# A change to a kernel

A Trainium2 kernel in raw Bass. Each change is traced through the code before it is run; then its result is given, and at the end why.

## The inputs

From the reference program:

~~~python
D_MODEL = 1024
BATCH = 1
SEQ = 512
DEPTH = 2
DEC_BATCH = 8
DEC_SEQ = 8
PAST_LEN = 1024
PAGE_SIZE = 128
D_A = D_MODEL // 2
CONV_W = 3
HD_B = 64
D_B = D_MODEL // 2
H_B = D_B // HD_B
R_W = 64
R_A = 64
R_G = 128
N_SHIFT = 3 * D_B + R_W + R_A + R_G
LNX_EPS = 64e-5
H_C = 4
DH_C = 64
Q_W = 2 * H_C * DH_C
K_W = 2 * H_C * DH_C
D_C = H_C * 2 * DH_C
SUBLN_EPS = 1e-5
Q_BLOCK = 128
N_IN = 3 * D_A + N_SHIFT + Q_W + K_W + D_C + 3 * D_MODEL
D_FF = 2816
NORM_EPS = 1e-6
kernel_name = 'hybrid_conv_rwkv7_diffattn_decoder_step'
~~~

The reference program's inputs, by name, type and shape:

~~~text
x_prompt: float32 [1, 512, 1024]
x_sample: float32 [8, 8, 1024]
cache_k: float32 [2, 80, 128, 8, 64]
cache_v: float32 [2, 80, 128, 4, 128]
state_wkv: float32 [2, 8, 8, 64, 64]
state_shift: float32 [2, 8, 1792]
state_conv: float32 [2, 8, 2, 512]
page_table: int32 [8, 8]
ffn1_norm: float32 [2, 1024]
ffn1_w_gate: float32 [2, 1024, 2816]
ffn1_w_up: float32 [2, 1024, 2816]
ffn1_w_down: float32 [2, 2816, 1024]
mix_norm: float32 [2, 1024]
w_in: float32 [2, 1024, 7936]
conv_w: float32 [2, 3, 512]
tm_mu: float32 [2, 1792]
w_up_w: float32 [2, 64, 512]
w0: float32 [2, 512]
a_up_w: float32 [2, 64, 512]
a0: float32 [2, 512]
g_up_w: float32 [2, 128, 512]
k_k: float32 [2, 512]
k_a: float32 [2, 512]
r_k: float32 [2, 8, 64]
lnx_w: float32 [2, 512]
lnx_b: float32 [2, 512]
lam_q1: float32 [2, 64]
lam_k1: float32 [2, 64]
lam_q2: float32 [2, 64]
lam_k2: float32 [2, 64]
subln_w: float32 [2, 128]
w_branch_a: float32 [2, 512, 1024]
w_branch_b: float32 [2, 512, 1024]
w_branch_c: float32 [2, 512, 1024]
w_out: float32 [2, 1024, 1024]
ffn2_norm: float32 [2, 1024]
ffn2_w_gate: float32 [2, 1024, 2816]
ffn2_w_up: float32 [2, 1024, 2816]
ffn2_w_down: float32 [2, 2816, 1024]
final_norm: float32 [1024]
~~~

## The kernel

This version passes the check below. Parts that the changes do not touch are left out, as marked.

~~~python
import math
from contextlib import ExitStack
import numpy as np
import concourse.bass as bass
from concourse import mybir
F32 = mybir.dt.float32
F32R = mybir.dt.float32r
I32 = mybir.dt.int32
ALU = mybir.AluOpType
ACT = mybir.ActivationFunctionType
AX = mybir.AxisListType
ds = bass.ds
P = 128
L = 2
D = 1024
KD = D // P
# ... lines 17 to 19 left out
ORDER = (0, 4, 1, 5, 2, 6, 3, 7)
TP, NB, TS = 512, 8, 8
NS = NB * TS
NT = TP + NS
NH = NT // 2
# ... lines 25 to 81 left out
    first = np.where(tt < TP, tt % W == 0, tt % TS == 0)
# ... lines 83 to 91 left out
class Steps:
    def __init__(self, sem, stage, book, new):
        self.sem, self.stage, self.book, self.new = sem, stage, book, new
        self.n, self.per, self.it, self.start = 0, 0, None, 0
        self.credit = book.get((stage, "per"), 0)
    def loop(self, it):
        if self.it is None:
# ... lines 99 to 105 left out
    def did(self, ins, name=None):
        ins.then_inc(self.sem, 1)
        self.n += 1
        if name is not None:
            assert self.new.get((self.stage, name), self.n) == self.n, (self.stage, name)
            self.new[(self.stage, name)] = self.n
    def own(self, eng):
        v = self.credit + self.n
        if self.it is not None:
# ... lines 115 to 118 left out
    def at(self, name):
        return self.credit + self.book.get((self.stage, name), 1)
    def wait(self, eng, name, it=0):
# ... lines 122 to 126 left out
class Weights:
    def __init__(self, core, steps, given):
        self.core = core
        self.A, self.V, self.Q = steps
# ... lines 131 to 134 left out
        self.freed = [None] * 5
# ... lines 136 to 138 left out
    def load(self, j, src):
        self.landed[j] += 1
        self.loads.append((j, src, self.freed[j]))
# ... lines 142 to 145 left out
    def plain(self, key, src):
# ... lines 147 to 149 left out
        self.freed[j] = f"lo{key}"
        self.block(key, self.core.raw_block[j][:, 0:src.shape[1], :], j, count)
    def send(self, sp, upto):
        core = self.core
        for n in range(self.sent, upto):
            j, src, free = self.loads[n]
            if n >= self.given:
                if free is not None:
# ... lines 158 to 160 left out
    def high(self, act):
# ... lines 162 to 166 left out
        if j is not None:
            act.wait_ge(self.core.block_in[j], count)
        if made is not None:
# ... lines 170 to 186 left out
class Sevens:
    def __init__(self, core, weights, steps, tag, before):
        self.core, self.weights, self.tag, self.before = core, weights, tag, before
        self.A, self.V, self.Q, self.G = steps
        self.at = {}
    def pair(self, p, parity, left, right, plain=False):
        w, raw = self.weights, self.core.raw_block
        j22 = 3 + parity
        n11 = w.load(0, left[:, 0:4, :])
        n22 = w.load(j22, right[:, 4:8, :])
        n12 = w.load(1, right[:, 0:4, :])
        n21 = w.load(2, left[:, 4:8, :])
# ... lines 199 to 205 stand in the diff
        n11, n12, n21, n22, j22 = self.at[p]
        key = f"{name}_{p}"
        if name == "B11":
            w.block(key, core.raw_block[0][:], 0, n11)
        elif name == "B12":
            w.block(key, core.raw_block[1][:], 1, n12)
        elif name == "B21":
            w.block(key, core.raw_block[2][:], 2, n21)
        elif name == "B22":
            w.block(key, core.raw_block[j22][:], j22, n22)
        elif name == "T1":
            w.block(key, core.raw_block[1][:], made=f"t1_{p}")
# ... lines 218 to 221 left out
        else:
            w.block(key, core.t2[:], made=f"t4_{p}")
    def blocks(self, first, count):
        for p in range(first, first + count):
            self.block(p, "B11")
            if p > first:
                self.block(p - 1, "T4")
                self.block(p - 1, "B22")
            for name in ("B21", "T2", "T1", "T3"):
                self.block(p, name)
    def plain_blocks(self, p):
        for name in ("B11", "B12", "B21", "B22"):
# ... lines 234 to 237 left out
    def sums_t31(self, dve, p):
        core, V = self.core, self.V
        n11, n12, n21, n22, j22 = self.at[p]
        raw = core.raw_block
        dve.wait_ge(core.block_in[1], n12)
        dve.wait_ge(core.block_in[j22], n22)
        if self.before_it(p) is not None:
            dve.wait_ge(V.sem, V.at(f"loT3_{self.before_it(p)}"))
        V.did(dve.tensor_tensor(core.t3[:], raw[j22][:], raw[1][:], ALU.subtract), f"t3_{p}")
        dve.wait_ge(core.block_in[0], n11)
        V.did(dve.tensor_tensor(raw[1][:], raw[1][:], raw[0][:], ALU.subtract), f"t1_{p}")
    def sum_t2(self, dve, p):
        core, V = self.core, self.V
        j22 = self.at[p][4]
        if self.before_it(p) is not None:
            dve.wait_ge(V.sem, V.at(f"loT4_{self.before_it(p)}"))
        dve.wait_ge(V.sem, V.at(f"t1_{p}"))
        V.did(dve.tensor_tensor(core.t2[:], core.raw_block[1][:], core.raw_block[j22][:], ALU.subtract), f"t2_{p}")
    def open_pair(self, dve, p):
        self.sums_t31(dve, p)
        self.sum_t2(dve, p)
    def scalar_first(self, act):
        for _ in range(2):
            self.weights.high(act)
    def vector_first(self, dve):
        for _ in range(2):
            self.weights.low(dve)
    def sum_t4(self, dve, p):
        core, V = self.core, self.V
        dve.wait_ge(core.block_in[2], self.at[p][2])
        dve.wait_ge(V.sem, V.at(f"loT2_{p}"))
        V.did(dve.tensor_tensor(core.t2[:], core.t2[:], core.raw_block[2][:], ALU.add), f"t4_{p}")
    def left(self, name):
        core = self.core
        if name[0] == "A":
            c0, t = 4 * (name[2] == "2"), slice(NH * (name[1] == "2"), NH * (name[1] == "2") + NH)
# ... lines 274 to 276 left out
    def product(self, pe, p, name, left, out, start, ready=None):
        core = self.core
        pe.wait_ge(self.V.sem, self.V.at(f"lo{name}_{p}"))
        w_hi, w_lo = self.weights.pieces(f"{name}_{p}")
        operand = self.left(left)
        for c in range(4):
            if ready is not None:
# ... lines 284 to 289 left out
    def y(self, p):
        return self.core.E[1][:, p % 2, 0:NH]
    def x(self):
        return self.core.D[0][:, 0, 0:NH]
    def z(self):
        return self.core.D[0][:, 1, 0:NH]
    def p4(self, pe, p):
        pe.wait_ge(self.A.sem, self.A.at(f"u3_{p}"))
        self.product(pe, p, "T4", "A22", self.y(p), False)
    def p3(self, pe, p):
        pe.wait_ge(self.V.sem, self.V.at(f"c22_{p}"))
# ... lines 301 to 312 stand in the diff
            for c in range(4):
                if not given:
                    pe.wait_ge(V.sem, V.at(f"{tag}lo{c0 + c}"))
                for half in range(2):
                    t, o = slice(half * NH, half * NH + NH), out[:, half, 0:NH]
                    pe.matmul(o, w_hi[:, c, :], core.h_hi[:, c0 + c, t], start=(c0 + c == 0), stop=False)
                    pe.matmul(o, w_hi[:, c, :], core.h_lo[:, c0 + c, t], start=False, stop=False)
                    mm = pe.matmul(o, w_lo[:, c, :], core.h_hi[:, c0 + c, t], start=False, stop=(c0 + c == KD - 1))
            self.Q.did(mm, f"used{name}_{p}")
# ... lines 322 to 328 stand in the diff
            self.p4(pe, p - 1)
            self.p3(pe, p - 1)
            pe.wait_ge(V.sem, V.at(f"g1_{p - 1}"))
        else:
            pe.wait_ge(V.sem, V.at(before))
        self.product(pe, p, "B21", "A12", self.x(), True)
        pe.wait_ge(self.A.sem, self.A.at(f"s1_{p}"))
        self.product(pe, p, "T2", "S2", self.y(p), False,
                     (lambda c: pe.wait_ge(V.sem, V.at(f"{tag}slo{c}"))) if second else None)
# ... lines 338 to 342 left out
    def plain_act(self, act, carried, tables):
        core, tag, ahead = self.core, self.tag, lambda: self.weights.high(act)
        if not carried:
            ahead()
            vec = self.own_vec
            for q in range(4):
# ... lines 349 to 389 stand in the diff
            act.wait_ge(self.V.sem, self.V.at(f"g1_{p - 1}"))
        self.A.did(act.activation(self.s1[:], self.y(p), ACT.Copy), f"s1_{p}")
    def copy_u2(self, act, p):
# ... lines 393 to 400 left out
    def c22(self, dve, p, out):
        dve.wait_ge(self.A.sem, self.A.at(f"u3_{p}"))
        dve.wait_ge(self.Q.sem, self.Q.at(f"usedT1_{p}"))
        self.V.did(dve.tensor_tensor(out, self.z(), self.u3[:], ALU.add), f"c22_{p}")
    def c12(self, dve, p, out):
        dve.wait_ge(self.A.sem, self.A.at(f"u2_{p}"))
        dve.wait_ge(self.Q.sem, self.Q.at(f"usedB22_{p}"))
        self.V.did(dve.tensor_tensor(out, self.z(), self.u2[:], ALU.add), f"c12_{p}")
    def g1(self, dve, p, out):
        dve.wait_ge(self.A.sem, self.A.at(f"s1_{p}"))
        dve.wait_ge(self.Q.sem, self.Q.at(f"usedB21_{p}"))
        self.V.did(dve.tensor_tensor(out, self.x(), self.s1[:], ALU.add), f"g1_{p}")
    def g2(self, dve, p, out):
        dve.wait_ge(self.Q.sem, self.Q.at(f"usedT4_{p}"))
        self.V.did(dve.tensor_tensor(out, self.y(p), self.core.rstd[:, NH:NT], ALU.mult), f"g2_{p}")
class FeedForward(Sevens):
    def __init__(self, core, l, which, weights, steps, first, tag, next_tag, before, next_vec, last=False, own_vec=None):
        super().__init__(core, weights, steps, tag, before)
        self.l, self.first, self.next_tag, self.next_vec, self.last = l, first, next_tag, next_vec, last
# ... lines 420 to 424 left out
        self.s1, self.u2, self.u3 = (tile(n, [P, NH]) for n in ("s1", "u2", "u3"))
        self.gate = [tile(f"gate{i}", [P, NT]) for i in range(2)]
        self.sil, self.up, self.prod = (tile(n, [P, NT]) for n in ("sil", "up", "prod"))
# ... lines 428 to 432 left out
        for h in range(2):
# ... lines 434 to 440 left out
            for j, c in enumerate(ORDER):
                for b, (lo, hi) in enumerate(self.parts):
                    weights.plain(self.down(h, j, b), wd[:, h * HF + lo:h * HF + hi, cols(c)])
                    if j == b == 0:
# ... lines 445 to 451 stand in the diff
        self.weights.send(sp, self.sends)
    def down_block(self, pe, h, j, b):
        out = self.core.D[1 - j % 2]
        lo, hi = self.parts[b]
        key = self.down(h, j, b)
        V = self.V
        if b == 0:
            if j >= 2:
                pe.wait_ge(V.sem, V.at(f"ev{self.tag}{h}_{j - 2}"))
            elif j == 1:
                pe.wait_ge(V.sem, V.at(f"c12_{self.first + h * HF + HF - 1}"))
            elif h == 1:
                pe.wait_ge(V.sem, V.at(f"ev{self.tag}0_{KD - 2}"))
        pe.wait_ge(V.sem, V.at(f"lo{key}"))
        w_hi, w_lo = self.weights.pieces(key)
        for c in range(lo, hi):
            if j == 0:
                pe.wait_ge(V.sem, V.at(f"{self.tag}a{h}_{c}"))
            for half in range(2):
                t, o = slice(half * NH, half * NH + NH), out[:, half, 0:NH]
# ... lines 472 to 475 left out
    def tensor(self, pe):
        core = self.core
        for h in range(2):
            p0 = self.first + h * HF
            for q in range(HF):
                if h == q == 0:
                    self.plain_pair(pe, p0, self.tag == "given")
                else:
                    self.turn(pe, p0 + q, f"ev{self.tag}0_{KD - 1}" if q == 0 else f"c12_{p0}" if (h, q) == (0, 1) else "pair")
# ... lines 485 to 490 left out
    def silu(self, act, p):
        act.wait_ge(self.V.sem, self.V.at(f"g2_{p}"))
        if p > self.first:
            act.wait_ge(self.V.sem, self.V.at(f"prod_{p - 1}"))
        self.A.did(act.activation(self.sil[:], self.gate[p % 2][:], ACT.Silu), f"silu_{p}")
# ... lines 496 to 499 left out
    def scalar(self, act, carried):
        core, ahead = self.core, lambda: self.weights.high(act)
        for h in range(2):
            p0 = self.first + h * HF
            for q in range(HF):
                p = p0 + q
                if h == q == 0:
                    self.plain_act(act, carried, "silu_and_others")
# ... lines 508 to 530 left out
            for j in range(KD):
                for b in range(3):
# ... lines 533 to 539 left out
                    if h == 1 and b == 2 and j >= 3 and j % 2 and not self.last:
                        core.sums_hi(act, j // 2 - 1, self.A, self.G, self.next_tag)
        ahead()
        self.end_act(act, KD - 1)
    def end_act(self, act, j):
        core, c = self.core, ORDER[j]
        act.wait_ge(self.V.sem, self.V.at(f"ev{self.tag}1_{j}"))
# ... lines 547 to 549 left out
    def times_up(self, dve, h, q):
# ... lines 551 to 555 left out
        self.V.did(dve.tensor_tensor(self.prod[:], self.up[:], self.sil[:], ALU.mult), f"prod_{p}")
# ... lines 557 to 561 left out
    def add_down(self, dve, h, j):
        core = self.core
        dve.wait_ge(self.Q.sem, self.Q.at(f"used{self.down(h, j, 2)}"))
        xs = core.x[:, ORDER[j], :].rearrange("p (b t) -> p b t", b=2)
        self.V.did(dve.scalar_tensor_tensor(xs, core.D[1 - j % 2][:, :, 0:NH], 0.5, xs, ALU.mult, ALU.add),
                   f"ev{self.tag}{h}_{j}")
    def vector(self, dve, carried, follow):
        core, V, ahead = self.core, self.V, lambda: self.weights.low(dve)
        r = core.rstd
        one, two = (slice(0, NH), slice(NH, NT))
        for h in range(2):
            p0 = self.first + h * HF
            for q in range(HF):
# ... lines 575 to 581 stand in the diff
                    ahead()
                    self.c22(dve, p - 1, self.up[:, two])
                    self.sum_t2(dve, p)
                    ahead()
                    self.g2(dve, p - 1, last_gate[:, two])
                    ahead()
# ... lines 588 to 593 stand in the diff
                ahead()
                dve.wait_ge(V.sem, V.at(f"g1_{p}"))
                V.did(dve.tensor_tensor(gate[:, one], gate[:, one], r[:, one], ALU.mult), f"g1r_{p}")
                ahead()
# ... lines 598 to 603 left out
            self.c22(dve, p, self.up[:, two])
            ahead()
            self.g2(dve, p, self.gate[p % 2][:, two])
            ahead()
            self.c12(dve, p, self.up[:, one])
            for j in range(KD):
                for b in range(3):
# ... lines 611 to 614 left out
                    if (j, b) == (KD - 1, 2) and h == 0:
                        self.open_pair(dve, p + 1)
# ... lines 617 to 622 left out
                    if h == 1 and j and b == 2:
                        core.tail_acc(dve, j - 1, self.A, V, self.next_tag)
                        if j >= 3 and j % 2 and not self.last:
                            core.sums_lo(dve, j // 2 - 1, self.A, V, self.next_tag)
# ... lines 627 to 633 left out
    def pool(self, pool, carried):
        core = self.core
        if not carried:
            for q in range(4):
                core.sums(pool, q, self.A, self.G, self.tag)
        for p in range(self.first, self.first + 2 * HF):
# ... lines 640 to 642 left out
            self.G.did(pool.tensor_tensor(self.sil[:], self.sil[:], core.rstd[:], ALU.mult), f"gr_{p}")
# ... lines 644 to 646 left out
class Project(Sevens):
    def __init__(self, core, l, runs, dest, weights, steps, first, tag, before, spills):
        super().__init__(core, weights, steps, tag, before)
        self.l, self.first, self.dest, self.spills, self.next_tag = l, first, dest, spills, None
        tile = core.region(f"project{l}", core.r0)
        self.s1, self.u2, self.u3 = (tile(n, [P, NH]) for n in ("s1", "u2", "u3"))
# ... lines 653 to 655 left out
        for q in range(self.pairs):
            left, right = (win[:, :, c * P:(c + 1) * P] for c in tiles[2 * q:2 * q + 2])
            self.pair(first + q, q % 2, left, right, q == 0)
# ... lines 659 to 661 left out
        self.block(first + self.pairs - 1, "B22")
        self.sends = len(weights.loads)
    def sync(self, sp):
        core, V = self.core, self.V
# ... lines 666 to 670 left out
        sp.wait_ge(V.sem, V.at(f"loB22_{last}"))
        sp.wait_ge(V.sem, V.at(f"loT1_{last}"))
# ... lines 673 to 683 left out
    def scalar(self, act, carried):
        ahead = lambda: self.weights.high(act)
        self.plain_act(act, carried, None)
# ... lines 687 to 702 left out
    def tile(self, p, s):
        return self.dest[:, 2 * (p - self.first) + s, :]
    def vector(self, dve, carried, follow):
        V, ahead = self.V, lambda: self.weights.low(dve)
        r = self.core.rstd
        one, two = (slice(0, NH), slice(NH, NT))
# ... lines 709 to 715 stand in the diff
                self.sums_t31(dve, p)
                ahead()
                self.c22(dve, p - 1, self.tile(p - 1, 1)[:, two])
                self.sum_t2(dve, p)
                ahead()
                self.g2(dve, p - 1, self.tile(p - 1, 0)[:, two])
                ahead()
# ... lines 723 to 728 stand in the diff
            ahead()
            dve.wait_ge(V.sem, V.at(f"g1_{p}"))
            scale(p, 0, one)
            ahead()
# ... lines 733 to 736 left out
        self.c22(dve, p, self.tile(p, 1)[:, two])
        self.g2(dve, p, self.tile(p, 0)[:, two])
# ... lines 739 to 741 left out
    def pool(self, pool, carried):
        pass
class Merge:
    def __init__(self, core, l, y, y_hi, y_lo, m_hi, m_lo, tile, weights, steps, next_tag, next_vec):
        self.core, self.l, self.weights = core, l, weights
        self.y, self.y_hi, self.y_lo, self.m_hi, self.m_lo = y, y_hi, y_lo, m_hi, m_lo
        self.A, self.V, self.Q, self.G = steps
        self.gates = [tile(f"gate{i}", [P, 3, NT]) for i in range(3)]
# ... lines 750 to 755 left out
        for n in range(self.branches):
            weights.plain(f"br{n}", wb[n % 3][:, :, n // 3 * P:(n // 3 + 1) * P])
            self.sends.append(len(weights.loads))
        for j, c in enumerate(ORDER):
# ... lines 760 to 766 stand in the diff
        for n in range(self.branches):
            self.weights.send(sp, self.sends[n])
            for c in {2: (0,), 3: (1, 2)}.get(n, ()):
                self.gates_for(sp, c)
# ... lines 771 to 773 left out
    def products(self, pe, key, hi, lo, out, first, last, ready):
        pe.wait_ge(self.V.sem, self.V.at(f"lo{key}"))
        w_hi, w_lo = self.weights.pieces(key)
        for c in range(4):
            if ready is not None:
                ready(c)
            for half in range(2):
                t, o = slice(half * NH, half * NH + NH), out[:, half, 0:NH]
                pe.matmul(o, w_hi[:, c, :], hi[:, c, t], start=(first and c == 0), stop=False)
                pe.matmul(o, w_hi[:, c, :], lo[:, c, t], start=False, stop=False)
                mm = pe.matmul(o, w_lo[:, c, :], hi[:, c, t], start=False, stop=(last and c == 3))
        self.Q.did(mm, f"used{key}")
    def tensor(self, pe):
        core, V = self.core, self.V
        for n in range(self.branches):
# ... lines 789 to 801 stand in the diff
        ahead = lambda: self.weights.high(act)
        def open_gates(c):
            act.wait_ge(core.gates_in[c % 3], 16 * (c // 3) + 16)
            A.did(act.activation(self.gates[c % 3][:], self.gates[c % 3][:], ACT.Sigmoid), f"open{c}")
        open_gates(0)
        for n in range(self.branches):
            ahead()
            if n % 3 == 2:
                c = n // 3
                act.wait_ge(V.sem, V.at(f"acc{c}"))
                A.did(act.activation(self.m_hi[:, c, :], self.acc[:], ACT.Copy), f"mhi{c}")
# ... lines 813 to 816 left out
        for j in range(KD):
            for b in range(2):
# ... lines 819 to 821 left out
                if b == 1 and j >= 3 and j % 2:
                    core.sums_hi(act, j // 2 - 1, A, self.G, self.next_tag)
        ahead()
        self.end_act(act, KD - 1)
    def end_act(self, act, j):
        core, c = self.core, ORDER[j]
        act.wait_ge(self.V.sem, self.V.at(f"evm{j}"))
# ... lines 829 to 831 left out
        core = self.core
        rows = core.gates_d.rearrange("p (b c) t -> p b c t", b=3)
        act.dma_start(self.gates[c % 3][:], rows[:, :, c, :]).then_inc(core.gates_in[c % 3], 16)
    def scalar_first(self, act):
        for _ in range(2):
            self.weights.high(act)
        for i in range(CB):
            if i == 0:
                act.wait_ge(self.core.late, 48 * (self.l + 1))
            self.A.did(act.activation(self.y_hi[1][:, i, :], self.y[:, CB + i, :], ACT.Copy), f"yhi{CB + i}")
        act.preload_act_table_set("sigmoid_and_others")
    def rest_y(self, dve, b, i):
        if b == 1:
            dve.wait_ge(self.A.sem, self.A.at(f"yhi{CB + i}"))
        self.V.did(dve.tensor_tensor(self.y_lo[b][:, i, :], self.y[:, b * CB + i, :], self.y_hi[b][:, i, :].bitcast(F32),
# ... lines 847 to 854 left out
                self.rest_y(dve, b, i)
    def vector(self, dve, carried, follow):
        core, A, V, Q = self.core, self.A, self.V, self.Q
        two = lambda t: t.rearrange("p (a t) -> p a t", a=2)
# ... lines 859 to 865 stand in the diff
                if c:
                    dve.wait_ge(V.sem, V.at(f"mlo{c - 1}"))
                V.did(dve.tensor_tensor(two(self.acc[:]), out, two(self.gates[c % 3][:, b, :]), ALU.mult), f"evb{n}")
                return
            if b == 2:
                dve.wait_ge(V.sem, V.at(f"ab{c}"))
            V.did(dve.tensor_tensor(two(self.part[:]), out, two(self.gates[c % 3][:, b, :]), ALU.mult), f"evb{n}")
            dve.wait_ge(V.sem, V.at(f"evb{n}"))
            V.did(dve.tensor_tensor(self.acc[:], self.acc[:], self.part[:], ALU.add), f"ab{c}" if b == 1 else f"acc{c}")
        def rest(n):
            c, b = divmod(n, 3)
            if b == 2:
                dve.wait_ge(A.sem, A.at(f"mhi{c}"))
                V.did(dve.tensor_tensor(self.m_lo[c // 4][:, c % 4, :], self.acc[:], self.m_hi[:, c, :].bitcast(F32), ALU.subtract),
                      f"mlo{c}")
        def add_out(j):
            dve.wait_ge(Q.sem, Q.at(f"usedout{j}_1"))
# ... lines 883 to 889 stand in the diff
            ahead()
            if n:
                rest(n - 1)
        for j in range(KD):
            for b in range(2):
# ... lines 895 to 902 left out
                elif j:
                    core.tail_acc(dve, j - 1, A, V, self.next_tag)
                    if j >= 3 and j % 2:
                        core.sums_lo(dve, j // 2 - 1, A, V, self.next_tag)
# ... lines 907 to 910 left out
    def pool(self, pool, carried):
        for q in range(4):
            self.core.sums(pool, q, self.A, self.G, self.next_tag)
class Core:
    def __init__(self, nc, ctx, io, book):
# ... lines 916 to 925 left out
        self.pe_steps, self.act_steps = sem("pe_steps"), sem("act_steps")
        self.dve_steps, self.pool_steps = sem("dve_steps"), sem("pool_steps")
# ... lines 928 to 944 left out
        at = BASE
# ... lines 946 to 959 left out
        self.rstd = fixed("norm_rstd", [P, NT])
        assert at <= BASE + 5120
        at = BASE + 5120
# ... lines 963 to 975 left out
        s_bytes = 4 * 4 * 4 * NH
# ... lines 977 to 982 left out
        self.s_hi = self.place("s_hi", [P, 4, 4, NH], self.s_at, F32R)
        self.s_lo = self.place("s_lo", [P, 4, 4, NH], self.s_at + s_bytes, F32R)
        self.s_raw = self.place("s_raw", [P, 4, 4, NH], self.s_at + s_bytes)
# ... lines 986 to 989 left out
        self.D = [ctx.enter_context(nc.psum_tensor(f"dense{s}", [P, 2, 512], F32)) for s in range(2)]
        self.E = [ctx.enter_context(nc.psum_tensor(f"extra{s}", [P, 2, 512], F32)) for s in range(2)]
# ... lines 992 to 995 left out
        def tile(name, shape, dt=F32):
            t = self.place(f"{prefix}_{name}", shape, here[0], dt)
            here[0] += (4 * int(np.prod(shape[1:])) + 31) // 32 * 32
            assert here[0] <= LIMIT, (prefix, name, here[0])
            return t
        tile.at = here
# ... lines 1002 to 1015 left out
        for i, (sem, n) in enumerate(sems):
# ... lines 1017 to 1028 left out
    def products(self, pe, k, s, hi, lo, out, bank_use=None, first=True, last=True, ready=None):
        pe.wait_ge(self.w_split, 2 * k + s + 3)
        if bank_use is not None:
            pe.wait_ge(self.evac[bank_use[0]], bank_use[1])
        chunks = hi.shape[1]
        for c in range(chunks):
            if ready is not None:
                ready(c)
            w_hi, w_lo = self.whi[s][:, c, :], self.wlo[s][:, c, :]
            for half in range(2):
                t = slice(half * NH, (half + 1) * NH)
                o = out[:, half, 0:NH]
                pe.matmul(o, w_hi, hi[:, c, t], start=(first and c == 0), stop=False)
                pe.matmul(o, w_hi, lo[:, c, t], start=False, stop=False)
                mm = pe.matmul(o, w_lo, hi[:, c, t], start=False, stop=(last and c == chunks - 1))
        mm.then_inc(self.mm_done, 1)
# ... lines 1045 to 1057 left out
    def fill_products(self, pe, units):
        for k in range(units):
# ... lines 1060 to 1062 left out
            for c in range(KD):
                w_hi, w_lo = self.whi[k % 2][:, c, :], self.wlo[k % 2][:, c, :]
                for half in range(2):
                    t = slice(half * NH, (half + 1) * NH)
                    o = self.D[1][:, half, 0:NH]
# ... lines 1068 to 1073 left out
    def fill_out(self, dve, k, stage):
# ... lines 1075 to 1077 left out
        two = lambda t: t.rearrange("p (a t) -> p a t", a=2)
        dve.tensor_tensor(two(stage[k % 2][:]), self.D[1][:, :, 0:NH], two(self.rstd[:]), ALU.mult).then_inc(self.f_out, 1)
# ... lines 1080 to 1082 left out
    def fill_queue(self, sp, l, first, units, stage, late=False):
# ... lines 1084 to 1093 left out
    def chase(eng, split, segments):
        k0 = 0
        for n, (pairs, unroll, finish, enter, *written) in enumerate(segments):
# ... lines 1097 to 1104 left out
            if enter is not None:
# ... lines 1106 to 1119 left out
    def sums(self, pool, q, A, G, tag):
        s = lambda i: self.s_raw[:, i, q, :]
        pool.wait_ge(A.sem, A.at(f"{tag}part{q + 4}"))
        G.did(pool.tensor_tensor(s(3), s(2), s(3), ALU.add), f"{tag}s1{q}")
# ... lines 1124 to 1128 left out
        G.did(pool.tensor_tensor(s(1), s(1), s(0), ALU.add), f"{tag}s4{q}")
    def sums_hi(self, act, q, A, G, tag):
        act.wait_ge(G.sem, G.at(f"{tag}s4{q}"))
        A.did(act.activation(self.s_hi[:, :, q, :], self.s_raw[:, :, q, :], ACT.Copy), f"{tag}shi{q}")
    def sums_lo(self, dve, q, A, V, tag):
        dve.wait_ge(A.sem, A.at(f"{tag}shi{q}"))
        V.did(dve.tensor_tensor(self.s_lo[:, :, q, :], self.s_raw[:, :, q, :], self.s_hi[:, :, q, :].bitcast(F32), ALU.subtract), f"{tag}slo{q}")
    def tail_act(self, act, j, c, A, V, tag, vec, plain=False):
# ... lines 1137 to 1149 left out
    def tail_acc(self, dve, j, A, V, tag):
        dve.wait_ge(A.sem, A.at(f"{tag}sq{j}"))
        dve.wait_ge(V.sem, V.at(f"{tag}acc{j - 1}" if j else f"{tag}zero"))
        V.did(dve.tensor_tensor(self.acc[:], self.acc[:], self.sq[:], ALU.add), f"{tag}acc{j}")
    def stat_pe(self, pe, tag, V, Q):
        if tag != "given":
            pe.wait_ge(V.sem, V.at(f"{tag}acc{KD - 1}"))
        for half in range(2):
            mm = pe.matmul(self.E[0][:, half, 0:NH], self.ones[:], self.acc[:, half * NH:(half + 1) * NH],
                           start=True, stop=True)
        Q.did(mm, f"{tag}stat")
    def stat_act(self, act, tag, A, Q):
        act.preload_act_table_set("sqrt_and_others")
        act.wait_ge(Q.sem, Q.at(f"{tag}stat"))
        A.did(act.activation(self.rstd[:].rearrange("p (a t) -> p a t", a=2), self.E[0][:, :, 0:NH], ACT.Sqrt,
                             bias=self.eps[:, 0:1], scale=1.0 / D), f"{tag}root")
    def stat_dve(self, dve, tag, next_tag, A, V, Q, half):
        dve.wait_ge(A.sem, A.at(f"{tag}root"))
        r = self.rstd[:, half * NH:(half + 1) * NH]
        V.did(dve.reciprocal(r, r), f"{tag}rstd{half}")
        if half == 0 and next_tag is not None:
# ... lines 1171 to 1201 left out
    def setup(self):
        nc, io, ev = self.nc, self.io, self.evac
# ... lines 1204 to 1209 left out
        A, V, Q, G = self.stage_steps("setup")
# ... lines 1211 to 1215 left out
        def first_weights(sp):
            left, right = (rows_of(n)[:, 0:KD, 0:P] for n in ("ffn1_w_gate", "ffn1_w_up"))
            sp.dma_start(self.raw_block[0][:], left[:, 0:4, :]).then_inc(self.w_loaded[0], 16)
            sp.dma_start(self.raw_block[3][:], right[:, 4:8, :]).then_inc(self.w_loaded[1], 16)
            sp.dma_start(self.raw_block[1][:], right[:, 0:4, :]).then_inc(self.w_loaded[0], 16)
            sp.dma_start(self.raw_block[2][:], left[:, 4:8, :]).then_inc(self.w_loaded[1], 16)
# ... lines 1222 to 1225 left out
        with nc.Block() as block:
# ... lines 1227 to 1251 left out
            def _(pe):
                def turn(c):
                    if c >= 2:
                        A.wait(pe, f"x{c - 2}")
                        V.wait(pe, f"xs{c - 2}")
# ... lines 1257 to 1276 left out
            def _(act):
# ... lines 1278 to 1289 left out
                for c in range(KD):
                    V.wait(act, f"xs{c}")
# ... lines 1292 to 1299 left out
            def _(dve):
                V.did(dve.memset(self.acc[:], 0.0), "hzero")
                def copy(c):
                    Q.wait(dve, f"x{c}")
                    V.did(dve.tensor_copy(self.x[:, c, TP:NT], self.D[c % 2][:, 1, 0:NS]), f"xs{c}")
                copy(0)
                copy(1)
                for c in range(KD):
# ... lines 1308 to 1311 left out
                    if c == KD - 3:
# ... lines 1313 to 1317 left out
                        V.did(dve.tensor_reduce(lsum[:], lprod[:].rearrange("a i (l d) -> a (i l) d", l=L), AX.X, ALU.add), "dots")
# ... lines 1319 to 1335 left out
        at = [a for lo, hi in ((12, 24), (32, 36))
              for a in range(self.r0 + lo * KB, self.r0 + hi * KB - 4 * DB + 1, 4 * DB)]
        assert len(at) >= 2 * NPG
        return at
    def prompt_attention(self, l, proj, y, vtok, tile):
        nc, io = self.nc, self.io
        A, V, Q, G = self.stage_steps("prompt")
# ... lines 1343 to 1347 left out
        S = [tile(f"S{i}", [P, 2, TP]) for i in range(2)]
# ... lines 1349 to 1392 left out
        with nc.Block() as block:
            @block.sync
            def _(sp):
# ... lines 1396 to 1399 left out
                for eng, led, t, out in ((None, A, ktok, "k"), (None, V, vtok, "v")):
                    w = 0 if t is ktok else 1
# ... lines 1402 to 1428 left out
            def _(pe):
# ... lines 1430 to 1447 left out
                for t in range(HC // 2):
# ... lines 1449 to 1460 left out
                    for u in range(NU):
                        g, i = divmod(u, TP // P)
                        if u + 2 < NU:
                            Vt.wait(pe, f"scaled{u}", t)
# ... lines 1465 to 1467 left out
                        if t * NU + u == 2 * NU - 1:
                            Gt.wait(pe, "conv1", t)
                            Vt.wait(pe, f"scaled{u - 1}", t)
# ... lines 1471 to 1524 left out
            def _(dve):
# ... lines 1526 to 1529 left out
                for t in range(HC // 2):
                    Vt.loop(t)
                    def maxima(u):
# ... lines 1533 to 1540 left out
                        Vt.did(dve.scalar_tensor_tensor(s[:, :, 0:n], self.E[u % 2][:, :, 0:n], 0.125, bias,
                                                        ALU.mult, ALU.add), f"scaled{u}")
# ... lines 1543 to 1547 left out
                    for u in range(NU):
# ... lines 1549 to 1559 left out
                        Vt.did(dve.scalar_tensor_tensor(s[:, 0, 0:n], s[:, 1, 0:n], r[:, 1:2], s[:, 0, 0:n],
                                                           ALU.mult, ALU.add), f"attn{u}")
# ... lines 1562 to 1564 left out
                        if ends_at(t * NU + u) is not None:
# ... lines 1566 to 1568 left out
            def _(pool):
# ... lines 1570 to 1579 left out
                for h in range(HC):
# ... lines 1581 to 1591 left out
                    xs = lambda j: flat(j, slice(TP, NT)).rearrange("p (b s) -> p b s", b=NB)
# ... lines 1593 to 1599 left out
                    Gt.did(pool.tensor_tensor(ext_s[:, :, 2:], xs(8), xs(0), ALU.mult))
                    Gt.own(pool)
                    ty, tys = tmp[:, 0:TP], tmp[:, TP:NT].rearrange("p (b s) -> p b s", b=NB)
                    for j in range(3):
# ... lines 1604 to 1610 left out
                        if j:
                            Gt.own(pool)
                            Gt.did(pool.tensor_tensor(tmp[:], tmp[:], tmp2[:], ALU.add))
# ... lines 1614 to 1624 left out
    def sample_attention(self, l, proj, y, vtok, tile):
        nc, io = self.nc, self.io
        A, V, Q, G = self.stage_steps("sample")
# ... lines 1628 to 1630 left out
        S = tile("S", [P, PAST + NS])
# ... lines 1632 to 1635 left out
        at = tile("at", [P, (NPG + 1) * HC * TS])
# ... lines 1637 to 1639 left out
        sq, rstd = norm("sq", [P, TP]), norm("rstd", [P, TP])
# ... lines 1641 to 1651 left out
        with nc.Block() as block:
# ... lines 1653 to 1692 left out
            def _(pe):
# ... lines 1694 to 1706 left out
                def scores(b):
# ... lines 1708 to 1710 left out
                    if b and head_at(b - 1) is not None:
# ... lines 1712 to 1727 left out
                for b in range(NB):
# ... lines 1729 to 1732 left out
                    if h is not None:
# ... lines 1734 to 1758 left out
            def _(act):
# ... lines 1760 to 1777 left out
                for b in range(NB):
# ... lines 1779 to 1788 left out
                    if h is not None:
# ... lines 1790 to 1793 left out
                        A.did(act.activation(rstd[:], self.D[1][:, 0, :], ACT.Ln, bias=self.eps[:, 1:2], scale=1.0 / P), f"log{h}")
# ... lines 1795 to 1801 left out
                    if h is not None:
                        A.did(act.activation(rstd[:], rstd[:], ACT.Exp, scale=-0.5), f"rstd{h}")
                    if head_at(b + 1) is not None:
# ... lines 1805 to 1819 left out
            def _(dve):
# ... lines 1821 to 1829 left out
                V.did(dve.scalar_tensor_tensor(e0[:], comb[:, 1, :], self.nlam[:], comb[:, 0, :], ALU.mult, ALU.add))
                for b in range(NB):
                    Q.wait(dve, f"scores{b}")
                    dve.scalar_tensor_tensor(S[:, 0:PAST].rearrange("p (a k) -> p a k", a=2), self.D[0][:], 0.125,
                                             past[:].rearrange("p (a k) -> p a k", a=2), ALU.mult, ALU.add)
                    V.own(dve)
                    V.did(dve.scalar_tensor_tensor(S[:, PAST:], self.D[1][:, 0, 0:NS], 0.125, new[:, b, :],
                                                   ALU.mult, ALU.add), f"scaled{b}")
# ... lines 1838 to 1855 left out
                    if h is not None:
                        yh = y[:, 8 + h, 0:TP]
                        A.wait(dve, f"rstd{h}")
                        V.did(dve.tensor_tensor(rstd[:], rstd[:], yh, ALU.mult))
                        V.own(dve)
                        V.did(dve.tensor_scalar(yh, rstd[:], self.vec[:, sw:sw + 1], self.one_li[:], ALU.mult, ALU.mult),
# ... lines 1862 to 1867 left out
    def project_shifted(self, l, z, last, tile):
        nc, io, ev = self.nc, self.io, self.evac
        A, V, Q, G = self.stage_steps("z")
# ... lines 1871 to 1874 left out
        with nc.Block() as block:
# ... lines 1876 to 1892 left out
            def _(pe):
                self.products(pe, 0, 0, self.h_hi, self.h_lo, self.D[0], (0, 1))
# ... lines 1895 to 1899 left out
                self.products(pe, 0, 1, self.h_hi, self.h_lo, self.D[1], (1, 1))
                with pe.Fori(0, pairs - 1) as k:
                    for s in range(2):
                        self.products(pe, k + 1, s, self.h_hi, self.h_lo, self.D[s], (s, k + 2))
# ... lines 1904 to 1909 left out
            def _(dve):
                def shift(k, j, _, s):
# ... lines 1912 to 1916 left out
                    dve.tensor_tensor(z[:, ds(c, 1), :].rearrange("p a (b t) -> p (a b) t", b=2), self.D[s][:, :, 0:NH],
                                      self.rstd[:].rearrange("p (b t) -> p b t", b=2), ALU.mult).then_inc(ev[s], 1)
                    dve.wait_ge(ev[s], k + 2)
# ... lines 1920 to 1930 left out
                    dve.scalar_tensor_tensor(zc, d[:], self.vec[:, ds(c + mu0, 1)], zc, ALU.mult, ALU.add)\
# ... lines 1932 to 1934 left out
    def recurrence(self, l, z, y, y_hi, y_lo, last, rows_out, tile):
        nc, io = self.nc, self.io
        A, V, Q, G = self.stage_steps("rwkv")
        At, Vt, Qt, Gt = self.stage_steps("rwkv", True)
        E, D = self.E, self.D
# ... lines 1940 to 1960 left out
        S = [tile(f"S{i}", [P, W]) for i in range(2)]
        SP, Xs, Us, so, carried = (tile(n, [P, W]) for n in ("SP", "Xs", "Us", "so", "carried"))
        omka = tile("omka", [P, CB])
        stage = [tile(f"stage{i}", [P, NT]) for i in range(2)]
        first, fills, per = FILL_PROMPT, 3 * KD - FILL_PROMPT, (3 * KD - FILL_PROMPT) // CB
# ... lines 1966 to 1969 left out
        two = lambda t: t.rearrange("p (a t) -> p a t", a=2)
# ... lines 1971 to 1984 left out
        with nc.Block() as block:
# ... lines 1986 to 2006 left out
            def _(pe):
# ... lines 2008 to 2015 left out
                for p in range(CB):
# ... lines 2017 to 2084 left out
                    for w in range(NW - 1):
# ... lines 2086 to 2094 left out
                        At.wait(pe, f"xs{w}", p)
# ... lines 2096 to 2124 left out
                    At.wait(pe, f"xs{w}", p)
# ... lines 2126 to 2159 left out
            def _(act):
# ... lines 2161 to 2180 left out
                for p in range(CB):
# ... lines 2182 to 2201 left out
                    Vt.wait(act, "before", p)
# ... lines 2203 to 2308 left out
                    Vt.did(dve.tensor_tensor(lw[:], cum[:], lw[:], ALU.subtract), "before")
# ... lines 2310 to 2451 left out
    def finish(self):
        nc, io = self.nc, self.io
        tile = self.region("final", self.r0)
        A, V, Q, G = self.stage_steps("final")
# ... lines 2456 to 2458 left out
        with nc.Block() as block:
# ... lines 2460 to 2475 left out
            def _(act):
# ... lines 2477 to 2481 left out
                V.wait(act, "rstd")
# ... lines 2483 to 2509 left out
    def build(self):
# ... lines 2511 to 2517 left out
        m_hi = self.place("m_hi", [P, KD, NT], self.r0, F32R)
        spot = lambda name, at: self.place(name, [P, CB, NT], self.r0 + at * KB, F32R)
        m_lo = [spot("m_lo_a", 8), spot("m_lo_b", 26)]
        y_hi = [spot("y_hi_a", 12), spot("y_hi_b", 30), spot("y_hi_c", 20)]
        y_lo = [spot("y_lo_a", 16), spot("y_lo_b", 34), spot("y_lo_c", 38)]
# ... lines 2523 to 2544 left out
        for l in range(L):
# ... lines 2546 to 2550 left out
            after = tile.at[0]
# ... lines 2552 to 2564 left out
    for _ in range(2):
# ... lines 2566 to 2584 left out
def kernel(**inputs):
# ... lines 2586 to 2589 left out
    def io_of(nc):
        io = {n: nc.dram_tensor(f"in_{n}_dram", a.shape, mybir.dt.from_np(a.dtype), kind="ExternalInput").ap()
              for n, a in arrays.items()}
        io.update({n: nc.dram_tensor(f"out_{n}_dram", shape, F32, kind="ExternalOutput").ap() for n, shape in _OUTS})
# ... lines 2594 to 2597 left out
~~~

## The check

Each version is built for the chip and then run in the instruction-level simulator with its race detector on. The run must end, and the outputs must be finite and agree with the reference within bounds. A version can fail by a data race, a semaphore race, a deadlock, NaN or inf, wrong values, a read of memory that it has not written, or a refusal by the build. The simulator fills memory that was never written with NaN and refuses most reads of bytes that still belong to an earlier tile. The race detector takes semaphore waits and drains, with what follows from them, as order. Queue order serves between TensorE's matmuls and transposes, except in the row-tile case below; on another engine it does not order a compute instruction's write after an earlier compute instruction's read, whatever the distance. It also counts as data races, when nothing orders them, two engines on one PSUM bank and 32-partition quadrant, reads included; two matmuls from different row tiles of one tiling mode into one bank and quadrant; and two Pool instructions in which different Q7 cores both read or both write the same 16 partitions, the cores being counted from each operand's start partition. A wait on an engine's compute instruction covers its earlier compute instructions. Most reads of SBUF or PSUM bytes last written under another tensor's name are refused, padding included.

## Change 1, to the kernel above

~~~diff
--- before.py
+++ after.py
@@ -199,7 +199,8 @@
         if plain:
             w.freed[0], w.freed[1], w.freed[2], w.freed[j22] = (f"lo{n}_{p}" for n in ("B11", "B12", "B21", "B22"))
         else:
-            w.freed[0], w.freed[1], w.freed[2], w.freed[j22] = f"t1_{p}", f"loT1_{p}", f"t4_{p}", f"loB22_{p}"
+            b11 = f"loB11_{p}" if p == self.first + 1 else f"t1_{p}"
+            w.freed[0], w.freed[1], w.freed[2], w.freed[j22] = b11, f"loT1_{p}", f"t4_{p}", f"loB22_{p}"
         self.at[p] = (n11, n12, n21, n22, j22)
     def block(self, p, name):
         w, core = self.weights, self.core
@@ -301,12 +302,12 @@
         self.product(pe, p, "B22", "S4", self.z(), False)
     def plain_pair(self, pe, p, given):
         core, V, tag = self.core, self.V, self.tag
-        E, D = core.E[1], core.D[0]
-        banks = ((E, "B11", 0), (D, "B12", 0), (E, "B21", 4), (D, "B22", 4))
+        left, right = core.D[1], core.D[0]
+        banks = ((left, "B11", 0), (right, "B12", 0), (left, "B21", 4), (right, "B22", 4))
         for n, (out, name, c0) in enumerate(banks):
-            if name == "B12" and self.before is not None:
-                pe.wait_ge(V.sem, V.at(self.before))
-            if name == "B21":
+            if n < 2 and self.before is not None:
+                pe.wait_ge(V.sem, V.at(self.before[n]))
+            if n == 2:
                 core.stat_pe(pe, tag, V, self.Q)
             pe.wait_ge(V.sem, V.at(f"lo{name}_{p}"))
             w_hi, w_lo = self.weights.pieces(f"{name}_{p}")
@@ -322,7 +323,8 @@
     def turn(self, pe, p, before):
         V, tag = self.V, self.tag
         second = p == self.first + 1
-        pe.wait_ge(V.sem, V.at(f"g2_{p - 1 if second else p - 2}"))
+        if not second:
+            pe.wait_ge(V.sem, V.at(f"g2_{p - 2}"))
         self.product(pe, p, "B11", "A11", self.y(p), True)
         first = before != "pair"
         if not first:
@@ -349,41 +351,43 @@
                 core.part(act, q, self.A, tag, vec)
                 core.part(act, q + 4, self.A, tag, vec)
         ahead()
+        if not carried:
+            core.sums_hi(act, 0, self.A, self.G, tag)
         core.stat_act(act, tag, self.A, self.Q)
         if tables is not None:
             act.preload_act_table_set(tables)
         ahead()
-        for q in range(3 if carried else 0, 4):
+        for q in range(3 if carried else 1, 4):
             if q == 2:
                 ahead()
             core.sums_hi(act, q, self.A, self.G, tag)
         if carried:
             ahead()
-    def plain_dve(self, dve, carried, gate, up, scaled):
+    def plain_dve(self, dve, carried, up, scaled):
         core, V, tag, p = self.core, self.V, self.tag, self.first
         ahead = lambda: self.weights.low(dve)
         two = lambda t: t.rearrange("p (b t) -> p b t", b=2)
         if not carried:
             ahead()
         ahead()
+        self.open_pair(dve, p + 1)
         core.stat_dve(dve, tag, self.next_tag, self.A, V, self.Q, 0)
         core.stat_dve(dve, tag, None, self.A, V, self.Q, 1)
         ahead()
-        self.open_pair(dve, p + 1)
-        dve.wait_ge(self.Q.sem, self.Q.at(f"usedB21_{p}"))
+        dve.wait_ge(self.Q.sem, self.Q.at(f"usedB22_{p}"))
         dve.wait_ge(V.sem, V.at(f"{tag}rstd1"))
-        V.did(dve.tensor_tensor(two(gate), core.E[1][:, :, 0:NH], two(core.rstd[:]), ALU.mult), f"g2_{p}")
-        for q in range(3 if carried else 0, 4):
-            if q == 2:
-                ahead()
-            core.sums_lo(dve, q, self.A, V, tag)
-        if carried:
-            ahead()
-        dve.wait_ge(self.Q.sem, self.Q.at(f"usedB22_{p}"))
         if scaled:
             V.did(dve.tensor_tensor(two(up), core.D[0][:, :, 0:NH], two(core.rstd[:]), ALU.mult), f"c12_{p}")
         else:
             V.did(dve.tensor_copy(two(up), core.D[0][:, :, 0:NH]), f"c12_{p}")
+        ahead()
+        core.sums_lo(dve, 3 if carried else 0, self.A, V, tag)
+    def plain_rest(self, dve, carried, gate):
+        core, p = self.core, self.first
+        two = lambda t: t.rearrange("p (b t) -> p b t", b=2)
+        for q in range(4 if carried else 1, 4):
+            core.sums_lo(dve, q, self.A, self.V, self.tag)
+        self.V.did(dve.tensor_tensor(two(gate), core.D[1][:, :, 0:NH], two(core.rstd[:]), ALU.mult), f"g2_{p}")
     def copy_s1(self, act, p):
         act.wait_ge(self.Q.sem, self.Q.at(f"usedB11_{p}"))
         if p > self.first + 1:
@@ -445,7 +449,7 @@
                         self.block(p0 + HF - 1, "T4")
                         self.block(p0 + HF - 1, "B22")
         self.sends = len(weights.loads)
-        self.after = f"ev{tag}1_{KD - 1}"
+        self.after = (f"ev{tag}1_{KD - 2}", f"ev{tag}1_{KD - 1}")
     def down(self, h, j, b):
         return f"{self.tag}d{h}_{j}_{b}"
     def sync(self, sp):
@@ -575,7 +579,7 @@
                 p = p0 + q
                 gate, last_gate = self.gate[p % 2], self.gate[1 - p % 2]
                 if h == q == 0:
-                    self.plain_dve(dve, carried, gate[:], self.up[:], False)
+                    self.plain_dve(dve, carried, self.up[:], False)
                     continue
                 if q and p > self.first + 1:
                     self.sums_t31(dve, p)
@@ -588,6 +592,8 @@
                     self.c12(dve, p - 1, self.up[:, one])
                 else:
                     ahead()
+                    if q and not h:
+                        self.plain_rest(dve, carried, last_gate[:])
                 self.sum_t4(dve, p)
                 ahead()
                 self.g1(dve, p, gate[:, one])
@@ -709,7 +715,7 @@
         def scale(p, s, t):
             out = self.tile(p, s)[:, t]
             V.did(dve.tensor_tensor(out, out, r[:, t], ALU.mult))
-        self.plain_dve(dve, carried, self.tile(self.first, 0), self.tile(self.first, 1), True)
+        self.plain_dve(dve, carried, self.tile(self.first, 1), True)
         for p in range(self.first + 1, self.first + self.pairs):
             later = p > self.first + 1
             if later:
@@ -723,6 +729,7 @@
                 self.c12(dve, p - 1, self.tile(p - 1, 1)[:, one])
             else:
                 ahead()
+                self.plain_rest(dve, carried, self.tile(self.first, 0))
             self.sum_t4(dve, p)
             ahead()
             self.g1(dve, p, self.tile(p, 0)[:, one])
@@ -760,7 +767,7 @@
             for b in range(2):
                 weights.plain(f"out{j}_{b}", wo[:, 4 * b:4 * b + 4, c * P:(c + 1) * P])
         self.sends.append(len(weights.loads))
-        self.after = f"evm{KD - 2}"
+        self.after = (f"evm{KD - 2}", f"evm{KD - 1}")
         self.tag = "merge"
     def sync(self, sp):
         core, V = self.core, self.V
@@ -789,13 +796,13 @@
             b = n % 3
             if n >= 2:
                 pe.wait_ge(V.sem, V.at(f"evb{n - 2}"))
-            self.products(pe, f"br{n}", self.y_hi[b], self.y_lo[b], core.D[n % 2], True, True,
+            self.products(pe, f"br{n}", self.y_hi[b], self.y_lo[b], core.D[1 - n % 2], True, True,
                           (lambda i, b=b: pe.wait_ge(V.sem, V.at(f"ylo{b * CB + i}"))) if n in (1, 2) else None)
         for j in range(KD):
             pe.wait_ge(V.sem, V.at(f"evb{self.branches - 2 + j}" if j < 2 else f"evm{j - 2}"))
             for b in range(2):
                 r = slice(4 * b, 4 * b + 4)
-                self.products(pe, f"out{j}_{b}", self.m_hi[:, r, :], self.m_lo[b], core.D[j % 2], b == 0, b == 1,
+                self.products(pe, f"out{j}_{b}", self.m_hi[:, r, :], self.m_lo[b], core.D[1 - j % 2], b == 0, b == 1,
                               (lambda i, b=b: pe.wait_ge(V.sem, V.at(f"mlo{4 * b + i}"))) if j == 0 else None)
     def scalar(self, act, carried):
         core, A, V = self.core, self.A, self.V
@@ -859,7 +866,7 @@
         ahead = lambda: self.weights.low(dve)
         def gated(n):
             c, b = divmod(n, 3)
-            out = core.D[n % 2][:, :, 0:NH]
+            out = core.D[1 - n % 2][:, :, 0:NH]
             dve.wait_ge(Q.sem, Q.at(f"usedbr{n}"))
             if b == 0:
                 dve.wait_ge(A.sem, A.at(f"open{c}"))
@@ -883,7 +890,7 @@
             if j == 0:
                 dve.wait_ge(core.spilled, 16)
             xs = two(core.x[:, ORDER[j], :])
-            V.did(dve.tensor_tensor(xs, core.D[j % 2][:, :, 0:NH], xs, ALU.add), f"evm{j}")
+            V.did(dve.tensor_tensor(xs, core.D[1 - j % 2][:, :, 0:NH], xs, ALU.add), f"evm{j}")
         for n in range(self.branches):
             if n:
                 gated(n - 1)
~~~

### Trace

1. The hunks, in order.
 - `pair`: for `p == self.first + 1`, block 0 is freed by `loB11_p` instead of `t1_p`.
 - `plain_pair`: B11/B21 move from E[1] to D[1]; B12/B22 stay in D[0]; `before` becomes a pair of names.
 - `turn`: the second pair no longer waits for `g2_{first}`.
 - `plain_act`: `sums_hi(0)` goes before `stat_act` when not carried.
 - `plain_dve`: `open_pair` moves up, `c12` comes before the sums, one `ahead` moves, and slo1..3 and g2 go to the new `plain_rest`.
 - `FeedForward.after` and `Merge.after` become tuples.
 - `vector` in FeedForward and Project calls `plain_rest` in the else branch.
 - Merge swaps D[n%2] for D[1-n%2] in products, `gated` and `add_out`.

2. Block 0. `t1` reads raw[0] (`raw[1] - raw[0]`), so does `loB11`. Does waiting for `loB11_{first+1}` cover t1? Lows run B11, B12, B21, B22, B11', B21', T2', T1', T3' (prime = first+1). Not carried: `vector_first` takes two, two `ahead` calls take B21 and B22, then `open_pair` issues t3, t1, t2, and the next `ahead` is B11'. Carried: the counts are 3 against 4 calls, so the first is B22 and the order is the same. The V count of loB11' therefore lies above that of t1', and a wait on it covers both. Pair first+2 and the h=1 opening keep `t1`, where the sums come after or before as in the unchanged code. `self.first` is set after `super().__init__` and before the pair calls in Project; in FeedForward it is set on the line after super. This closes.

3. `open_pair` earlier. It waits for blocks 1, j22 and 0 of first+1. Their frees are loB12_first, loB11_first and, where an earlier pair used it, that use of block 4, all produced before this point. Block 2, freed by loB21_first, is also already done. No load needed here depends on the stat. t1' writes raw[1] only after block_in[1] has landed. T2's `made` wait is met earlier than before. No cycle.

4. D[1] in `plain_pair`. Who last read D[1]? In FeedForward, `down_block` uses `D[1 - j % 2]`: j=6 gives D[1], j=7 gives D[0]. `after` is (ev..6, ev..7), and n=0 (D[1]) waits for the first, n=1 (D[0]) for the second. In Merge after the change, `D[1 - j % 2]` gives evm6 for D[1] and evm7 for D[0]. Both match. n=2 continues D[1] with c0=4, so `start` is false and the sum from c=0..3 is kept; only D[0] and E[0] are touched between, which are other banks. That fits the skill page PSUM, under which a start clears only the bank it writes.

5. Merge bank swap. Products n=0 writes D[1], `gated(0)` reads D[1]; n=1 D[0]; n=2 D[1] after evb0; n=23 D[0]. Out j=0 waits for evb22, whose bank is D[1], and writes D[1]. j=1 waits for evb23 and writes D[0]. j=2 waits for evm0, D[1]. `add_out` reads the same index. All four places agree.

6. `turn` at p=first+1 without the g2 wait. B11' goes to `y(p)` = E[1][:, p%2]. The plain pair no longer uses E[1]. Its former readers are g1, g2 or copies of the previous feed-forward half, earlier on DVE than the ev names PE has waited for, or on ACT before names that DVE had waited for. p=first+2 waits for `g2_{first}`, and first+3 for g2 of first+1, which frees that bank. B21' writes x() in D[0] and waits for `c12_{p0}`, the reader of D[0].

7. Next write of D[1]: `down_block` h=0, j=0 has no bank wait of its own. Closed by `pe.wait_ge(V.sem, V.at(f"g2_{p - 2}"))`.

8. `plain_rest` reads D[1] with no Q wait. B21 at n=2 precedes B22 at n=3 on PE, and DVE waited for `usedB22_p` in `plain_dve`; PE completes matmuls in order, as the Trainium skill says on TensorE. rstd1 was waited for too. Destination: FeedForward p=first+1, `last_gate = gate[1 - p % 2]` = gate[first%2], the same tile as before. Project uses tile(first, 0). g1' writes the other tile.

9. The sums. Not carried: slo0 in `plain_dve`, then range(1,4). Carried: slo3, then range(4,4), empty. Every q once. T2' waits slo c before each c, so it gets 0..3; s_lo shares bytes with s_raw, but slice q is rewritten only after shi q. Early `sums_hi(0)` waits for s4 of q 0, which needs parts that ACT emitted before; no DVE step stands between.

10. Deadlock over weight slots, taking two slots as the tightest. low B11' needs used B21: PE needs the stat matmul, fed by acc7, already done. low B21' needs used B22, already waited. low T2' needs used B11', which no longer waits on g2. low T1' needs used B21', which needs c12, done. low T3' needs used T2', which needs s1' and slo3, given in `plain_rest` before. The chain runs forward. Had the old g2 wait stayed, low T2' would close a ring with two slots; its removal fits.

11. ACT against g2_first. DVE now does g2_first after low T2', which needs high T2' from ACT. If `silu(first)` came before that high, there would be a ring. The ACT calls of the second pair are left out (508-530), so this cannot be settled; in the general pair g2 also stands after two `ahead` calls, so such an order would be natural. ACT's copy_s1 for first+1 waits only for usedB11', free of g2.

12. Counts of `ahead`: DVE had 4 / 3 (not carried / carried) and has 4 / 3; ACT is unchanged. So highs and lows stay paired.

13. Readers of `self.before` and `.after`: printed code indexes them only in `plain_pair`; the build's passing lines are left out. Names ev..6 and evm6 are both recorded by `did`.

14. Forecast: no printed line yields a race or wrong value. The riskiest new access is DVE's late read of D[1] in g2_first, closed by the usedB22 wait on one side and turn(first+2)'s g2 wait on the other. The remaining doubt is the unseen ACT order at silu. A pass is expected.

Verdict before the run: it passes the check (chance of passing: 82 in 100).

### Result

The version passed the check. It also gave the right result on a Trainium2 chip.

## Why change 1 passed

A near version failed with a data race:

~~~text
RaceCondition: Single-core race (core 0)
READ(block11_69) without proper synchronization with prior op WRITE(block11_69) that updates block_in0 to 48, but this READ only waited on block_in0 >= 32. The prior op is SDMA packets on HWDGE queue of SP (qSPDynamicHW) engines 0,1,2,3,4,5,6,7,8,9,10,11,12,13,14,15 (#32 on engine 0).
Prior Instruction I-532 :  SP DMACopy wait:S[dve_steps]>=6 out=[dt.float32@block11_69_set:[[512, 128], [128, 4], [1, 128]]] in=[dt.float32@in_ffn1_w_gate_dram_set+256:[[2816, 128], [360448, 4], [1, 128]]] queue=qSPDynamicHW mode=Copy oob_is_err=True cce_op=AluOpType.bypass single_packet=False ant_dge_precooked=True  update:S[block_in0]+=16
[cut]
~~~

From that version to this one:

~~~diff
--- before.py
+++ after.py
@@ -200,5 +200,6 @@
             w.freed[0], w.freed[1], w.freed[2], w.freed[j22] = (f"lo{n}_{p}" for n in ("B11", "B12", "B21", "B22"))
         else:
-            w.freed[0], w.freed[1], w.freed[2], w.freed[j22] = f"t1_{p}", f"loT1_{p}", f"t4_{p}", f"loB22_{p}"
+            b11 = f"loB11_{p}" if p == self.first + 1 else f"t1_{p}"
+            w.freed[0], w.freed[1], w.freed[2], w.freed[j22] = b11, f"loT1_{p}", f"t4_{p}", f"loB22_{p}"
         self.at[p] = (n11, n12, n21, n22, j22)
     def block(self, p, name):
@@ -363,5 +364,5 @@
         if carried:
             ahead()
-    def plain_dve(self, dve, carried, gate, up, scaled):
+    def plain_dve(self, dve, carried, up, scaled):
         core, V, tag, p = self.core, self.V, self.tag, self.first
         ahead = lambda: self.weights.low(dve)
@@ -579,5 +580,5 @@
                 gate, last_gate = self.gate[p % 2], self.gate[1 - p % 2]
                 if h == q == 0:
-                    self.plain_dve(dve, carried, gate[:], self.up[:], False)
+                    self.plain_dve(dve, carried, self.up[:], False)
                     continue
                 if q and p > self.first + 1:
@@ -715,5 +716,5 @@
             out = self.tile(p, s)[:, t]
             V.did(dve.tensor_tensor(out, out, r[:, t], ALU.mult))
-        self.plain_dve(dve, carried, self.tile(self.first, 0), self.tile(self.first, 1), True)
+        self.plain_dve(dve, carried, self.tile(self.first, 1), True)
         for p in range(self.first + 1, self.first + self.pairs):
             later = p > self.first + 1
~~~

The delicate place is the reuse of weight block 0. `self.open_pair(dve, p + 1)` now runs before the `ahead()` that splits B11 of the pair first+1. `t1` still reads `raw[0]`, but is no longer its last reader. The kept line is `b11 = f"loB11_{p}" if p == self.first + 1 else f"t1_{p}"`: SP refills block 0 only after the low part, which follows t1 on DVE.

The near version freed the block at `t1_{p}`. With four lows, then t3, then t1, that step is number 6, matching `wait:S[dve_steps]>=6`. Before the change the two reciprocals of `stat_dve` and the low of B11 also came first, so t1 would have been at least 9. The named DMA takes `in_ffn1_w_gate` at +256, the third column tile, and raises `block_in0` to 48. The reader waited for 32, the second load, so it is likely the high or low split of B11 of first+1. The rule is the checker's: a DMA's write after another engine's earlier read needs a wait or an explicit drain, with what follows from them, that covers that read. That the low split covers ACT's high split rests on left-out lines. The near version's failure on a chip was not run.

The bank moves hold too: the pair in `after` names the last readers of D[1] and D[0], and `usedB22` covers the late read of D[1].

The trace in hindsight. The forecast was right. Step 2 decided it: it orders t1 before loB11 and finds that the wait covers both. It does not say that freeing at t1 would now be too early, nor does it treat ACT's high split as a reader of block 0. Step 10 is false at "slo3, given in `plain_rest` before" for the carried case: there `core.sums_lo(dve, 3 if carried else 0, self.A, V, tag)` gives slo3 in `plain_dve`, as step 9 has it. Step 6 wrongly counts `g1` among the readers of E[1]: the printed `g1` reads `self.x()`, which lies in D[0]; the readers of `y(p)` include `g2` and `copy_s1`. Steps 2 and 10 rest on left-out lines for the split order and the slot count; step 5 for the 24 branches. The pass settles the doubt of step 11 over silu and that of step 13 over other readers of `after`. The recounts in steps 4, 5, 8 and 12 hold.

To carry over. When a reader of a DMA-filled buffer is moved ahead of another reader, check that the step which frees the buffer for the next load is still at or after its last reader, counting the steps on the freeing engine.
